# A change to a kernel

A Trainium2 kernel in raw Bass. Each change is traced through the code before it is run; then its result is given, and at the end why.

## The inputs

From the reference program:

~~~python
D_MODEL = 1024
BATCH = 1
SEQ = 256
DEPTH = 2
EPS = 1e-6
ROPE_THETA = 10000.0
D_FF = 2816
GDN_HEADS = 4
GDN_DK = 128
GDN_DV = 128
GDN_CONV = 4
GDN_CHUNK = 64
RET_HEADS = 4
RET_DK = 64
RET_DV = 128
RET_CHUNK = 64
DIL_HEADS = 4
DIL_DH = 128
DIL_PATTERNS = ((128, 1), (512, 4), (2048, 16))
DIFF_HEADS = 4
DIFF_DK = 64
DIFF_DV = 128
Q_BLOCK = 128
GDN_QK_W = GDN_HEADS * GDN_DK
GDN_V_W = GDN_HEADS * GDN_DV
GDN_CONV_W = 2 * GDN_QK_W + GDN_V_W
RET_QK_W = RET_HEADS * RET_DK
RET_V_W = RET_HEADS * RET_DV
IN0_SPLITS = (GDN_CONV_W, GDN_V_W, GDN_HEADS, GDN_HEADS, RET_QK_W, RET_QK_W, RET_V_W, RET_V_W)
IN0_W = sum(IN0_SPLITS)
MIX0_W = GDN_V_W + RET_V_W
DIL_W = DIL_HEADS * DIL_DH
DIFF_QK_W = DIFF_HEADS * 2 * DIFF_DK
DIFF_V_W = DIFF_HEADS * DIFF_DV
IN1_SPLITS = (DIL_W, DIL_W, DIL_W, DIFF_QK_W, DIFF_QK_W, DIFF_V_W)
IN1_W = sum(IN1_SPLITS)
MIX1_W = DIL_W + DIFF_V_W
MEM_LEN = 256
GROUP_WIDTH = D_MODEL // 2
D_MIX = 3 * GROUP_WIDTH
MOBA_HEAD_DIM = 64
def setup_inputs(seed=0):
    out = dict(first_inputs(seed))
    for name, value in second_inputs(seed + 1).items():
        if name != "x":
            out[name + "_2"] = value
    return out
def setup_inputs(seed=0):
    import zlib
    import numpy as np
    out = dict(_drawn_inputs(seed))
    spreads = {}
    factors = {'l0_ffn1_norm': 3.757,
     'l0_gdn_norm': 5.034,
     'l0_ffn2_norm': 6.21,
     'l1_ffn1_norm': 6.699,
     'l1_mix_norm': 3.939,
     'l1_lambda_q1': 5.287,
     'l1_lambda_k1': 7.792,
     'l1_lambda_q2': 4.146,
     'l1_lambda_k2': 7.163,
     'l1_diff_norm': 6.354,
     'l1_ffn2_norm': 8.0,
     'norm_g_2': 4.076,
     'moba_q_norm_2': 8.0,
     'moba_k_norm_2': 8.0,
     'hgrn_lb_logits_2': 3.26,
     'hgrn_o_norm_2': 6.318,
     'mem_norm_g_2': 8.0,
     'mem_q_norm_2': 8.0,
     'mem_k_norm_2': 8.0}
    for name, (base, spread) in spreads.items():
        noise = np.random.default_rng([zlib.crc32(name.encode()), seed]).standard_normal(out[name].shape)
        drawn = base * np.exp(spread * noise) if base else spread * noise
        out[name] = jnp.asarray(drawn.astype(out[name].dtype))
    for name, factor in factors.items():
        out[name] = (out[name] * factor).astype(out[name].dtype)
    return out
~~~

## The kernel

This version passes the check below. Parts that the changes do not touch are left out, as marked.

~~~python
import math
from contextlib import ExitStack
import numpy as np
import concourse.bass as bass
from concourse import mybir
F32 = mybir.dt.float32
F32R = mybir.dt.float32r
I32 = mybir.dt.int32
U32 = mybir.dt.uint32
ALU = mybir.AluOpType
ACT = mybir.ActivationFunctionType
AX = mybir.AxisListType.X
P = 128
SEQ = 256
TILES = SEQ // P
D = 1024
DC = D // P
# ... lines 18 to 28 left out
WORK = 15408
# ... lines 30 to 45 left out
SMALL = {}
_at = 0
for _name, _n in [("conv", 48), ("wab", 64), ("alog", 4), ("dt", 4), ("gdn", 1), ("diff", 1), ("lam", 4),
                  ("lb", 8), ("mq0", 1), ("mk0", 1), ("sq0", 1), ("sk0", 1), ("ho0", 1),
                  ("mq1", 1), ("mk1", 1), ("sq1", 1), ("sk1", 1), ("ho1", 1)]:
    SMALL[_name] = (_at, _n)
    _at += _n
SMALL_W = _at
def tables():
    i = np.arange(P)
    part, free = i[:, None], i[None, :]
# ... lines 57 to 74 stand in the diff
    causal = np.where(dist >= 0, 0.0, -1e38).astype(f)
    times = ((dist >= 0) & (dist <= 128)).astype(f)
    for r in (4, 16):
        times = times + ((dist >= 0) & (dist % r == 0)).astype(f)
    union = np.where(times > 0, 0.0, -1e38).astype(f)
    rel = np.concatenate([np.arange(SEQ)[None, :] - part, free - part], axis=1).astype(np.float64)
    ret = [np.where(rel >= 0, np.exp(np.maximum(rel, 0) * math.log(1 - 2.0 ** (-5 - h))), 0.0) * 0.125
           for h in range(4)]
    cos64, sin64 = rope(64)
    cos128, sin128 = rope(128)
    diag16 = (part // 16 == free // 16).astype(f)
    def below(b):
        return ((part // (2 * b) == free // (2 * b)) & (part % (2 * b) >= b) & (free % (2 * b) < b)).astype(f)
    levels = [((part // (2 * b) == free // (2 * b)) & (part % (2 * b) < b) & (free % (2 * b) >= b)).astype(f)
              for b in (64, 32, 16, 8, 4, 2, 1)]
    keep = np.ones((P, SEQ), f)
    keep[:, ::P] = 0
    half = 8
# ... lines 93 to 109 stand in the diff
    for s in sets:
        where, at_ = {}, 0
        for name, a in s:
            where[name] = (at_, a.shape[1])
            at_ += a.shape[1]
        arrays.append(np.ascontiguousarray(np.concatenate([np.asarray(a, f) for _, a in s], axis=1)))
        places.append(where)
    return arrays, places
TABLES, PLACES = tables()
TABLE_W = max(t.shape[1] for t in TABLES[1:])
RESIDUALS = {"mix0": "ffn0", "ffn1": "out0", "ffn2": "ffn1", "mix1": "ffn2", "ffn3": "out1", "final": "ffn3",
# ... lines 121 to 127 stand in the diff
    return [[(engine, kind, (units[r - lag],)) for engine, kind, lag in steps if 0 <= r - lag < len(units)]
            for r in range(len(units) + max(lag for _, _, lag in steps))]
def lagged(steps, units):
    return sum(rounds(steps, units), [])
# ... lines 132 to 153 left out
HALVED = {"split_hi": "half_hi", "split_lo": "half_lo"}
def half_split(step, part):
    e, kind, (n,) = step
    return e, HALVED[kind], (n, part)
NORM_COLS = [("pe", "cn_sum", 1), ("act", "cn_sq", 0), ("act", "cn_rstd", 1), ("dve", "cn_use", 1)]
ATTEND = [("pe", "turn_p", 2), ("pe", "scores", 0), ("pe", "attend", 3), ("act", "p_cols", 2), ("dve", "divide", 1),
# ... lines 160 to 167 stand in the diff
            -1, 0, 1, 2, 3, 4, 5, 6]
EVACUATED_BY_DVE = {("in0", k) for k in range(12)}
def late_splits_of(before):
    out = [("dve", "split_lo", (LATE[before][0] - 1,))]
    for n in range(*LATE[before]):
        out += [("act", "split_hi", (n,)), ("dve", "split_lo", (n,))]
# ... lines 174 to 179 left out
    before = RESIDUALS.get(tag)
# ... lines 181 to 191 left out
    before = RESIDUALS.get(tag, "")
# ... lines 193 to 235 left out
def delta_rounds():
# ... lines 237 to 239 left out
    out += merge(rounds(NORM_COLS, [("dq", 0), ("dq", 1), ("dk", 0), ("dk", 1)]),
                 [[("pe", "cumsum", ())], [("dve", "gc", ()), *gaps[0]], gaps[1] + decays[0], decays[1], masks[0], masks[1]])
    out += [both(("pe", "kk"), ("dve", "a_low")) + both(("dve", "a_diag")) + [("act", "silu", ("in0", 9)), ("act", "logs", ())],
            both(("pe", "turn_a"), ("dve", "base16")) + both(("pe", "kq"), ("dve", "qk_decay")),
            both(("dve", "m_first")) + both(("pe", "pow2"), ("act", "pow2_n"), ("dve", "pow2_a")), both(("pe", "pow4"), ("act", "pow4_n"), ("dve", "pow4_a")),
            both(("pe", "pow8"), ("act", "pow8_a"), ("dve", "pow8_m")), both(("pe", "pow16"), ("dve", "pow16_m"))]
    doubling = [both(("pe", "turn_m"), ("act", "t_rows"), ("pool", "corner", 0))]
# ... lines 247 to 255 stand in the diff
def delta_tail():
    o = BASE["out0"]
    pe = [("double_y", 2, 0), ("turn_again", 2, 0), ("double_y", 2, 1), ("turn_again", 2, 1), ("double", 2, 0), ("double", 2, 1), ("ret_out", 0), ("ret_out", 1), ("u", 0),
          ("cn_sum", ("ro", 0)), ("state",), ("ret_out", 2), ("from_state",), ("ret_out", 3), ("u", 1), ("cn_sum", ("ro", 1)),
          ("delta_out", 0), ("delta_out", 1), ("out_part", "out0", 0, 0, 2), ("cn_sum", ("do", 0)), ("out_part", "out0", 0, 2, 4),
          ("cn_sum", ("do", 1)), ("out_part", "out0", 0, 4, 8), ("panel", "out0", 1), ("panel", "out0", 2), ("panel", "out0", 3)]
    act = [("y", 2, 0), ("t_again", 2, 0), ("y", 2, 1), ("t_again", 2, 1), ("evacuate", "in0", 13), ("half_hi", o + 1, 0), ("half_hi", o + 1, 1), ("cn_sq", ("ro", 0)), ("v_new", 0),
# ... lines 263 to 283 left out
def paired_heads(l):
    out = [[] for _ in range(16)]
    pair = lambda p, *steps: [(e, k, ((f"moba{l}", h),)) for e, k in steps for h in (2 * p, 2 * p + 1)]
# ... lines 287 to 299 left out
    for r in range(4 + 2):
        out[8 + r] += single(r, ("dve", "mask_max"), ("act", "exp")) + single(r - 1, ("dve", "divide"))
        out[8 + r] += (single(r + 1, ("pe", "scores")) if r else []) + single(r - 1, ("pe", "turn_p"), ("act", "p_cols")) + single(r - 2, ("pe", "attend"))
    return out
def last_mixer(l):
    hgrn, ahead = hgrn_rounds(l)
    hgrn[ahead + 9] += [("act", "silu", (f"in2_{l}", 15)), ("act", "logs", ())]
    n = ahead + 9
    qk = [(f"mq{l}", 0), (f"mk{l}", 0), (f"mq{l}", 1), (f"mk{l}", 1)]
# ... lines 309 to 315 stand in the diff
    if l == 0:
        load, *stats = mem_norm(1)
        chains += [[[]] * (h + 1) + [[load]]]
# ... lines 319 to 345 left out
def order():
# ... lines 347 to 374 left out
    out += delta_tail() + [("pool", "load", ("tab2",)), ("pool", "load", ("mem0",))]
    out += ffn_steps(1) + ffn_tail(1, "ffn2") + ffn_steps(2) + ffn_tail(2, "mix1") + norm_steps("mix1") + [("dve", "lam_mul", ())]
    first, second, *others = panel_list("in1", None, 0, 4)
    out += first[:1] + [("pe", "half", ("in1", 1, 0)), ("pe", "norm_sum", ("mix1",)), ("act", "rstd", ("mix1",)), ("pe", "half", ("in1", 1, 1))]
    out += first[1:] + second[1:] + [("pe", "lam_sum", ()), ("pe", "rstd_rows", ("mix1",)), ("dve", "rstd_cols", ("mix1",))]
    out += others[0] + [("dve", "ropes_scaled", ()), ("act", "lam_exp", ()), ("dve", "lam", ())] + others[1]
# ... lines 381 to 387 stand in the diff
    out += weave(merge(ropes, heads, [[]] * 7 + norms, [[]] * 9 + [[("dve", "gate_out", (("dil", 0),))]]),
                 halves(panel_list("in1", None, 8)), BESIDE_1)
    out += late_splits("in1") + [("dve", "gate_out", (("dil", 1),))]
    out += [("pool", "load", ("tab3",)), ("pool", "load", ("pos",))] + panel_steps("out1")
# ... lines 392 to 398 left out
    for l in range(2):
# ... lines 400 to 407 left out
        beside = {0: square[:1], 1: total[:1] + square[1:], 2: total[1:] + [("dve", "f_abs", (l,))], 3: []}
# ... lines 409 to 421 left out
        for half in range(2):
            out += [("dve", "last_rows", (t, half)), ("pool", "store", (t, half))]
    return out
ORDER = order()
# ... lines 426 to 432 left out
def at(engine, kind, *args):
    return COUNT_AT[engine, kind, args]
def build(nc, x_in, mem_in, pos_in, panels, gains, small_in, tab0, tab1, tab2, tab3, out):
    with ExitStack() as ctx:
        def sb(name, shape, dt=F32):
            return ctx.enter_context(nc.sbuf_tensor(name, shape, dt))
        def sem(name):
            return ctx.enter_context(nc.semaphore(name))
# ... lines 441 to 447 left out
        pair = sb("pair", [P, 2048])
        xn = sb("xn", [P, TILES * D])
# ... lines 450 to 458 left out
        work = sb("work", [P, WORK])
        ps = ctx.enter_context(nc.psum_tensor("ps", [P, 8, 512], F32))
# ... lines 461 to 467 left out
        def tab(s, name):
            a, n = PLACES[s][name]
            return table[:, a:a + n]
        def sm(name, j=0, n=1):
            a, _ = SMALL[name]
            return small[:, a + j:a + j + n]
        def region(a, *shape):
            n = int(np.prod(shape))
            v = work[:, a:a + n]
            if len(shape) == 2:
                return v.rearrange("p (a b) -> p a b", a=shape[0])
            if len(shape) == 3:
                return v.rearrange("p (a b c) -> p a b c", a=shape[0], b=shape[1])
            return v
        def grid(ap, a):
            return ap.rearrange("p (a b) -> p a b", a=a)
        def spread(ap, n):
            return ap.rearrange("p (a b) -> p a b", a=1).broadcast_to([P, n, ap.shape[1]])
# ... lines 486 to 489 left out
        qk = region(3120, 8, SEQ)
        vc = region(5168, 4, SEQ)
        z0 = region(6192, 4, SEQ)
        rqk = region(7216, 4, SEQ)
# ... lines 494 to 504 left out
        v_beta = region(0, TILES, 4, P)
# ... lines 506 to 510 left out
        cqk = region(0, 8, SEQ)
        cv = region(2048, TILES, 512)
        dv = region(3072, TILES, 512)
        dqk = region(7168, 8, SEQ)
        km = region(0, 4, SEQ)
        vm = region(1024, TILES, 512)
        mo_qk = region(2048, 8, SEQ)
# ... lines 518 to 536 left out
        cos_a = table[:, TABLE_W - 512:TABLE_W - 256]
        sin_a = table[:, TABLE_W - 256:TABLE_W]
        ang, turns = region(5120, SEQ), region(6144, SEQ)
# ... lines 540 to 550 left out
        done = {e: sem(f"{e}_done") for e in ("pe", "act", "dve", "pool")}
        pe_done, act_done, dve_done, pool_done = (done[e] for e in ("pe", "act", "dve", "pool"))
        act_chain, dve_chain = sem("act_chain"), sem("dve_chain")
        panel_loaded = [sem(f"panel_loaded_{i}") for i in range(SLOTS)]
        panel_hi, panel_lo, panel_used = sem("panel_hi"), sem("panel_lo"), sem("panel_used")
        gate_added, gate_scaled = sem("gate_added"), sem("gate_scaled")
        silu_done, silu_scaled, up_added = sem("silu_done"), sem("silu_scaled"), sem("up_added")
        gate_read, gate_hi, gate_ready = sem("gate_read"), sem("gate_hi"), sem("gate_ready")
        first_hi, first_lo = sem("first_hi"), sem("first_lo")
        upper_hi = sem("upper_hi")
        upper_order = [a[0] for e, k, a in ORDER if (e, k) == ("act", "half_hi") and a[1] == 0]
        x_loaded = [sem(f"x_loaded_{b}") for b in range(PAIRS)]
        first_loaded = [[sem(f"first_loaded_{n}_{b}") for b in range(PAIRS - 1)] + [panel_loaded[n]] for n in (0, 1)]
        loads = ["gains", "const"] + [a[0] for e, k, a in ORDER if k == "load"]
        loaded = {n: sem(f"loaded_{n}") for n in loads}
        stored = sem("stored")
# ... lines 567 to 585 stand in the diff
        for g in range(2):
            s2 = slice(2 * g, 2 * g + 2)
            s4 = slice(4 + 2 * g, 6 + 2 * g)
            ones, ones64 = cst("ones"), cst("ones64")
            norms["dq", g] = (qk[:, s2], ones, 1.0, P ** -0.5, qk[:, s2], None, None, g, ("act", "conv_silu", g))
            norms["dk", g] = (qk[:, s4], ones, 1.0, 1.0, qk[:, s4], None, None, g, ("act", "conv_silu", 2 + g))
# ... lines 592 to 630 left out
        def score_bank(unit, m, back=False):
# ... lines 632 to 711 left out
        xn_cols = xn[:, :].rearrange("p (c t) -> p c t", c=DC)
        gain_rows = region(14384, D)[0:len(GAINS), :]
        last_use = {}
# ... lines 715 to 721 stand in the diff
            for e, kind, args in ORDER:
                if e == engine:
                    handlers[kind](*args)
# ... lines 725 to 741 left out
        def _(sp):
            sp.dma_start(const[:], tab0).then_inc(loaded["const"], 16)
            sp.dma_start(gain_rows, gains).then_inc(loaded["gains"], 16)
# ... lines 745 to 750 left out
            def load_panel(n):
# ... lines 752 to 754 left out
                if kind in ("early", "late"):
                    a = 0 if kind == "early" else D // 2
                    for m in range(2):
                        to = raw[:, s, 1024 * m:1024 * m + 1024].rearrange("p (c d) -> p c d", c=2)
                        low = panels[b + 6 * i + 3 * m + 4].rearrange("p (c d) -> p c d", c=2)
                        sp.dma_start(to, low[:, :, a:a + D // 2]).then_inc(panel_loaded[s], 16)
# ... lines 761 to 770 left out
        def _(pool):
            def load(tag):
                if tag == "tab1":
                    pool.wait_ge(panel_used, 2)
                if tag in last_use:
                    pool.wait_ge(done[last_use[tag][0]], at(*last_use[tag]))
                to, of_ = places[tag]
                pool.dma_start(to, of_).then_inc(loaded[tag], 16)
            def zero():
                nc.gpsimd.memset(raw_qkv[:, :, 0:4], 0.0)
                nc.gpsimd.memset(zero4, 0.0).then_inc(pool_done, 1)
            def corner(s, t):
                pool.wait_ge(dve_done, at("dve", "base16", t))
                pool.wait_ge(pe_done, at("pe", "double_y", s - 1, t) if s else at("pe", "pow4", t))
                nc.gpsimd.tensor_tensor(pw_n[:, t], a_low[:, t], spread(tab(1, ("e16", "e32", "e64")[s]), 4), ALU.mult).then_inc(pool_done, 1)
            def k_level(l, v):
                if v == 0:
                    pool.wait_ge(act_done, at("act", "k_gate", l))
                pool.wait_ge(act_done, at("act", "decay_f", l, v))
# ... lines 790 to 795 stand in the diff
                    pool.wait_ge(pool_done, at("pool", "add", tag, b - 1))
                nc.gpsimd.tensor_tensor(pair[:, 0:512], pair[:, 0:512], pair[:, 512 * b:512 * b + 512], ALU.add).then_inc(pool_done, 1)
            def store(t, half):
                c = slice(512 * half, 512 * half + 512)
                pool.wait_ge(dve_done, at("dve", "last_rows", t, half))
# ... lines 801 to 807 stand in the diff
                pe.matmul(o, l[0], r[0], start=start, stop=False, skip_group_check=shared)
                pe.matmul(o, l[0], r[1], start=False, stop=False, skip_group_check=shared)
                return pe.matmul(o, l[1], r[0], start=False, stop=stop, skip_group_check=shared)
            def weight(slot, c, a, n, width):
                return [w[:, slot, c * width + a:c * width + a + n] for w in (w_hi, w_lo)]
            def product(slot, bank, form, half, c, first, shared, slots=range(DC)):
                o = ps[:, bank, SEQ * half:SEQ * (half + 1)]
# ... lines 815 to 838 left out
            def up_two(slot, bank, n, j=None, step=0, slots=range(DC), tag=None, columns=range(DC)):
                if n > 1:
                    pe.wait_ge(panel_lo, of(j, n + 1, step))
                for c in columns:
                    if n < 2 and c % 2 == 0:
                        pe.wait_ge(first_lo if c < DC - 2 else panel_lo, 3 * n + c // 2 + 1 if c < DC - 2 else n + 1)
# ... lines 845 to 875 left out
            def gate_first(f, b):
# ... lines 877 to 881 left out
            def down_half(f, p, upper, g, quarters, first, last):
                n = BASE[f"ffn{f}"] + p
                for d in range(4):
                    bank = 4 * upper + d
# ... lines 886 to 897 left out
            def ffn(f):
                b, c = BASE[f"ffn{f}"], f * UPS
                for p in range(2, FFN_LOOP):
# ... lines 901 to 905 left out
                    elif kind == "up":
                        pe.wait_ge(up_added, c + i)
                        if f in (1, 2) and i == 1:
                            pe.wait_ge(act_done, at("act", "rstd", f"ffn{f}"))
# ... lines 910 to 916 left out
            def up_first(f):
                n = BASE[f"ffn{f}"] + 1
                up_two(n % SLOTS, up_bank(f, 0), n, slots=[slot_of(f"ffn{f}", i) for i in range(DC)])
            def ffn_down(f, p):
                kind, i = FFN_PARTS[p]
                c = f * UPS
                pe.wait_ge(panel_lo, BASE[f"ffn{f}"] + p + 1)
# ... lines 924 to 933 left out
            def panel(name, k, parts=(0, 1), pieces=range(DC)):
# ... lines 935 to 951 left out
                else:
# ... lines 953 to 955 left out
                    if k >= 2:
                        e, *read = evac(name, k - 2)
                        pe.wait_ge(done[e], at(e, *read))
# ... lines 959 to 966 left out
            def out_part(name, k, a, b):
                panel(name, k, pieces=range(a, b))
            def turn_gains():
                pe.wait_ge(loaded["const"], 16)
                pe.wait_ge(loaded["gains"], 16)
# ... lines 972 to 999 left out
            def norm_sum(tag):
                pe.wait_ge(pool_done, at("pool", "add", tag, PAIRS - 1))
# ... lines 1002 to 1005 left out
                pe.matmul(o, cst("ones"), pair[:, SEQ:2 * SEQ], start=False, stop=True).then_inc(pe_done, 1)
# ... lines 1007 to 1028 left out
            def cumsum():
                pe.wait_ge(dve_done, at("dve", "g"))
                pe.wait_ge(loaded["tab1"], 16)
# ... lines 1032 to 1038 left out
            def turn_v(t):
# ... lines 1040 to 1042 left out
            def turn_k():
                pe.wait_ge(dve_done, at("dve", "v_beta", 0))
                heads(ps[:, 2], lambda h: qk[:, 4 + h, tok(0)], None, turn=True).then_inc(pe_done, 1)
            def kk(t):
                pe.wait_ge(dve_done, at("dve", "cn_use", ("dk", 1)))
                heads(ps[:, delta_bank(t, 0)], lambda h: qk[:, 4 + h, tok(t)], lambda h: qk[:, 4 + h, tok(t)]).then_inc(pe_done, 1)
# ... lines 1049 to 1061 left out
            def pow8(t):
# ... lines 1063 to 1073 left out
            def kq(t):
                pe.wait_ge(act_done, at("act", "decay", t))
                heads(ps[:, 2 + t], lambda h: qk[:, 4 + h, tok(t)], lambda h: qk[:, h, tok(t)]).then_inc(pe_done, 1)
            def double_y(s, t):
                pe.wait_ge(act_done, at("act", "t_rows", t))
                pe.wait_ge(pool_done, at("pool", "corner", s, t))
# ... lines 1080 to 1090 left out
            def u(t):
# ... lines 1092 to 1095 left out
                heads(ps[:, t], lambda h: m_mat[:, t, h], lambda h: v_beta[:, t, h]).then_inc(pe_done, 1)
# ... lines 1097 to 1099 left out
            def from_state():
                pe.wait_ge(act_done, at("act", "state_copy"))
                heads(ps[:, 1], lambda h: qk[:, 4 + h, tok(1)], lambda h: state[:, h]).then_inc(pe_done, 1)
            def delta_out(g):
                pe.wait_ge(act_done, at("act", "v_new", 1))
                pe.wait_ge(dve_done, at("dve", "q_decayed"))
# ... lines 1106 to 1111 left out
            def ret_scores(h):
                pe.wait_ge(dve_done, at("dve", "rope", ("r64", 1)))
# ... lines 1114 to 1121 left out
                return pe.matmul(o if full else o[:, P:SEQ], v1, second, start=False, stop=True, skip_group_check=True)
            def ret_out(h):
                pe.wait_ge(dve_done, at("dve", "ret_decay", h))
# ... lines 1125 to 1143 stand in the diff
                if unit[0] in ("mq0", "mq1") and unit[1] == 0:
                    pe.wait_ge(dve_done, at("dve", "level_in", int(unit[0][2]), 7))
                if unit[0] == "fo":
# ... lines 1147 to 1149 left out
                pe.matmul(ps[:, bank], ones, sq[norm_index[unit] % 2], start=True, stop=True).then_inc(pe_done, 1)
            def scores(unit):
                maps, _, _, full, _, _, _, ready = atts[unit]
                pe.wait_ge(done[ready[0]], at(*ready))
# ... lines 1154 to 1159 left out
                for m, (q, k) in enumerate(maps):
                    bank = ps[:, score_bank(unit, m)]
# ... lines 1162 to 1165 left out
            def turn_p(unit):
# ... lines 1167 to 1170 left out
                p, bank = probs[:, i % 2, 0], ps[:, 2 + i % 2]
# ... lines 1172 to 1180 left out
            def attend(unit):
# ... lines 1182 to 1186 left out
                if unit[0].startswith("moba") and unit[1] == 0:
                    pe.wait_ge(dve_done, at("dve", "cn_use", ("ho" + unit[0][4:], 1)))
# ... lines 1189 to 1201 left out
            def level(l, v):
                pe.wait_ge(dve_done, at("dve", "q_level", l, v))
                pe.wait_ge(pool_done, at("pool", "k_level", l, v))
# ... lines 1205 to 1221 left out
                ins.then_inc(pe_done, 1)
            steps("pe", {"ffn": ffn, "up_first": up_first, "ffn_down": ffn_down, "panel": panel, "half": half_panel, "out_part": out_part, "gate_first": gate_first, "turn_gains": turn_gains, "turn_x": turn_x,
                         "turn_back": turn_back, "norm_sum": norm_sum, "rstd_rows": rstd_rows, "ab_mm": ab_mm, "cumsum": cumsum, "turn_v": turn_v,
# ... lines 1225 to 1231 stand in the diff
            chained = [0]
            def step(ins):
                chained[0] += 1
                ins.then_inc(act_chain, 1)
                act.wait_ge(act_chain, chained[0])
            def split_hi(n, j=None, step_=0):
# ... lines 1238 to 1242 left out
            def half_hi(n, part):
# ... lines 1244 to 1249 left out
            def first_hi_(n, b):
                c = slice(QUARTER * b, QUARTER * b + QUARTER)
                act.wait_ge(first_loaded[n][b], 16)
                nc.scalar.activation(w_hi[:, n, c], raw[:, n, c], ACT.Copy).then_inc(first_hi if b < PAIRS - 1 else panel_hi, 1)
            def ffn(f):
# ... lines 1255 to 1262 left out
            def again_hi(f, k):
                p = next(p for p, part in enumerate(FFN_PARTS) if AGAIN.get(part) == k)
                act.wait_ge(panel_used, BASE[f"ffn{f}"] + p + 1)
                kept = grid(g_kept[:, 2 * k - 2:2 * k].rearrange("p a b -> p (a b)"), 4)
                nc.scalar.activation(blocks_again(k)[:, :, 0], kept, ACT.Copy).then_inc(act_done, 1)
            def wab_hi():
                act.wait_ge(loaded["small"], 16)
                nc.scalar.activation(wab_h[:], sm("wab", 0, 64), ACT.Copy).then_inc(act_done, 1)
            def sumsq_(tag, t, half):
                act.wait_ge(loaded[tag], 16)
# ... lines 1273 to 1281 left out
            def sq_(tag, b):
                src, (e, *ready) = squared(tag, b)
                act.wait_ge(done[e], at(e, *ready))
                if tag == "ffn0":
                    act.wait_ge(dve_done, at("dve", "x_lo", tag, 2 * b + 1))
                nc.scalar.activation(grid(pair[:, 512 * b:512 * b + 512], 2), src, ACT.Square).then_inc(act_done, 1)
# ... lines 1288 to 1291 left out
            def x_hi(tag, c):
                src, (e, *ready) = column_of(tag, c)
                act.wait_ge(done[e], at(e, *ready))
# ... lines 1295 to 1302 left out
                if tag == "pre1":
                    act.wait_ge(panel_used, BASE["out2_0"] + N_OF["out2_0"] if c < 4 else BASE["mem1"] + N_OF["mem1"])
# ... lines 1305 to 1309 left out
            def evacuate(name, k):
                to, form, func = dest[name, k]
# ... lines 1312 to 1320 left out
                else:
                    nc.scalar.activation(to, src, func).then_inc(act_done, 1)
            def silu(name, k):
                e, *ready = evac(name, k)
                act.wait_ge(done[e], at(e, *ready))
# ... lines 1326 to 1328 left out
            def tap(p):
                act.wait_ge(pool_done, at("pool", "zero"))
                act.wait_ge(loaded["small"], 16)
# ... lines 1332 to 1361 left out
            def copy_back(to, bank, n=4):
                return nc.scalar.activation(to, grid(ps[:, bank], n), ACT.Copy).then_inc(act_done, 1)
# ... lines 1364 to 1369 left out
            def pow8_a(t):
                act.wait_ge(pe_done, at("pe", "pow8", t))
# ... lines 1372 to 1387 left out
            def cn_sq(unit):
                src, *_, ready = norms[unit]
                act.wait_ge(done[ready[0]], at(*ready))
                if unit[0] in ("mq0", "mq1") and unit[1] == 0:
                    act.wait_ge(dve_done, at("dve", "q_level", int(unit[0][2]), 7))
                    act.wait_ge(pool_done, at("pool", "k_level", int(unit[0][2]), 7))
                nc.scalar.activation(grid(sq[norm_index[unit] % 2], 2), src, ACT.Square).then_inc(act_done, 1)
            def cn_rstd(unit):
                _, _, inv, _, _, _, _, bank, _ = norms[unit]
                i = norm_index[unit]
                act.wait_ge(pe_done, at("pe", "cn_sum", unit))
                if i >= 2:
                    act.wait_ge(dve_done, at("dve", "cn_use", norm_list[i - 2]))
# ... lines 1401 to 1414 left out
            def p_cols(unit):
                i, full = att_index[unit], atts[unit][3]
                act.wait_ge(pe_done, at("pe", "turn_p", unit))
                if i >= 2:
                    act.wait_ge(pe_done, at("pe", "attend", att_list[i - 2]))
# ... lines 1420 to 1428 left out
            def sines():
                act.wait_ge(dve_done, at("dve", "angle"))
                nc.scalar.activation(sin_a, sin_a, ACT.Sin)
                nc.scalar.activation(cos_a, cos_a, ACT.Sin).then_inc(act_done, 1)
# ... lines 1433 to 1458 left out
        def _(dve):
            chained = [0]
            def step(ins):
                chained[0] += 1
                ins.then_inc(dve_chain, 1)
                dve.wait_ge(dve_chain, chained[0])
# ... lines 1465 to 1472 left out
            def half_lo(n, part):
# ... lines 1474 to 1482 left out
            def first_lo_(n, b):
                c = slice(QUARTER * b, QUARTER * b + QUARTER)
                if b < PAIRS - 1:
                    dve.wait_ge(first_hi, (PAIRS - 1) * n + b + 1)
                else:
                    dve.wait_ge(panel_hi, n + 1)
                tt(w_lo[:, n, c], raw[:, n, c], w_hi[:, n, c].bitcast(F32), ALU.subtract).then_inc(first_lo if b < PAIRS - 1 else panel_lo, 1)
            def split_lo(n, j=None, step_=0):
# ... lines 1491 to 1493 left out
            def ffn(f):
                b, c = BASE[f"ffn{f}"], f * UPS
                for p in range(FFN_LOOP):
                    kind, i = FFN_PARTS[p]
                    if kind == "gate":
                        a = gate_bank(f, i)
                        dve.wait_ge(panel_used, b + p + 1)
                        nc.vector.tensor_reduce(grid(gate_x, 2), ps[:, a:a + 2].rearrange("p b (k n) -> p b n k", k=2), AX, ALU.add).then_inc(gate_added, 1)
                        if i == 0:
                            dve.wait_ge(act_done, at("act", "rstd", f"ffn{f}"))
# ... lines 1504 to 1508 left out
                    elif kind == "up":
                        a = up_bank(f, i)
                        dve.wait_ge(panel_used, b + p + 1)
                        nc.vector.tensor_reduce(grid(up_x, 2), ps[:, a:a + 2].rearrange("p b (k n) -> p b n k", k=2), AX, ALU.add).then_inc(up_added, 1)
# ... lines 1513 to 1556 left out
            def scale(tag, t):
                dve.wait_ge(act_done, at("act", "row_rstd", "mem0", t))
                dve.wait_ge(loaded[tag], 16)
# ... lines 1560 to 1569 left out
            def ropes_scaled():
                dve.wait_ge(loaded["tab2"], 16)
                a, _ = PLACES[2]["cos64"]
                b, _ = PLACES[2]["cos128"]
                tt(grid(table[:, a:a + 512], 2), grid(table[:, a:a + 512], 2), rb(2), ALU.mult)
                finish(tt(grid(table[:, b:b + 512], 2), grid(table[:, b:b + 512], 2), rb(2), ALU.mult))
            def x_lo(tag, c):
                src, _ = column_of(tag, c)
# ... lines 1578 to 1580 left out
            def evacuate(name, k):
                to, _, _ = dest[name, k]
# ... lines 1583 to 1622 left out
            def q_decayed():
                finish(tt(q_dec, q_dec, qk[:, 0:4, P:SEQ], ALU.mult))
            def v_beta_(t):
                dve.wait_ge(pe_done, at("pe", "turn_v", t))
                finish(tt(v_beta[:, t], grid(ps[:, 2 + t], 4), along(beta[:, 4 * t:4 * t + 4], P), ALU.mult))
            def k_decayed():
                dve.wait_ge(pe_done, at("pe", "turn_k"))
# ... lines 1630 to 1649 left out
            def pow8_m(t):
                dve.wait_ge(pe_done, at("pe", "pow8", t))
# ... lines 1652 to 1661 left out
            def v_less():
                dve.wait_ge(pe_done, at("pe", "from_state"))
                tmp = grid(xn[:, 0:512], 4)
                step(tt(tmp, grid(ps[:, 1], 4), along(bge[:, 0:4], P), ALU.mult))
                finish(tt(v_beta[:, 1], v_beta[:, 1], tmp, ALU.subtract))
            def ret_decay(h):
                dve.wait_ge(pe_done, at("pe", "ret_scores", h))
# ... lines 1669 to 1680 stand in the diff
                step(nc.vector.tensor_copy(act_hi[:, b:b + 2], grid(y32, 2)))
                finish(tt(act_lo[:, b:b + 2], grid(y32, 2), act_hi[:, b:b + 2].bitcast(F32), ALU.subtract))
            def cn_use(unit):
                src, _, _, k, to, gate, b, _, _ = norms[unit]
                dve.wait_ge(act_done, at("act", "cn_rstd", unit))
                r = grid(rs[norm_index[unit] % 2], 2)
                if to is not None:
# ... lines 1688 to 1693 left out
            def gate_out(unit):
                gate, bank, last = gates[unit]
                dve.wait_ge(pe_done, at("pe", "attend", last))
# ... lines 1697 to 1705 left out
            def mask_max(unit):
                maps, _, _, full, mask, _, k, _ = atts[unit]
                i = att_index[unit]
                dve.wait_ge(pe_done, at("pe", "scores", unit))
                if i >= 2:
                    dve.wait_ge(pe_done, at("pe", "turn_p", att_list[i - 2]))
                for m in range(len(maps)):
                    for q, (a, b) in enumerate(spans(full)):
                        to, s = probs[:, i % 2, m, a:b], ps[:, score_bank(unit, m), a:b]
# ... lines 1715 to 1720 left out
            def divide(unit):
                maps, _, _, full, _, times, _, _ = atts[unit]
# ... lines 1723 to 1748 left out
            def angle():
                dve.wait_ge(loaded["pos"], 16)
                dve.wait_ge(loaded["tab3"], 16)
# ... lines 1752 to 1800 left out
            def gap_f(l, v):
                if v >= 2:
                    dve.wait_ge(pool_done, at("pool", "k_level", l, v - 2))
                to = dec_f[v % 2]
                if v < 7:
                    b = 64 >> v
                    split = lambda r: r.rearrange("p h (n c) -> p (h n) c", c=2 * b)
                    a_, t_ = split(fh), split(to)
# ... lines 1809 to 1814 left out
            def q_level(l, v):
                dve.wait_ge(act_done, at("act", "decay_f", l, v))
                if v >= 2:
                    dve.wait_ge(pe_done, at("pe", "level", l, v - 2))
                finish(tt(q_l[v % 2], qh, dec_f[v % 2], ALU.mult))
            def level_in(l, v):
                dve.wait_ge(pe_done, at("pe", "level", l, v))
                if v < 7:
                    a, _ = PLACES[3]["levels"]
# ... lines 1824 to 1840 left out
def kernel(**inputs):
# ... lines 1842 to 1849 left out
    def ffn(name):
# ... lines 1851 to 1898 left out
~~~

## The check

Each version is built for the chip and then run in the instruction-level simulator with its race detector on. The run must end, and the outputs must be finite and agree with the reference within bounds. A version can fail by a data race, a semaphore race, a deadlock, NaN or inf, wrong values, a read of memory that it has not written, or a refusal by the build. The simulator fills memory that was never written with NaN and refuses most reads of bytes that still belong to an earlier tile.

## Change 1, to the kernel above

~~~diff
--- before.py
+++ after.py
@@ -57,18 +57,11 @@
     f = np.float32
     upper = (part <= free).astype(f)
     strict_low = (part > free).astype(f)
-    def swap(n, half, signs=True, width=None):
-        m = np.zeros((P, P), f)
-        for g in range(0, P, n):
-            for d in range(half):
-                m[g + d + half, g + d] = -1.0
-                m[g + d, g + d + half] = 1.0
-        return m
     def rope(dim):
         inv = (np.float32(10000.0) ** (-np.arange(0, dim, 2, dtype=f) / f(dim))).astype(f)
         ang = (np.arange(SEQ, dtype=f)[None, :] * inv[:, None]).astype(f)
-        reps = P // (dim // 2)
-        return np.tile(np.cos(ang), (reps, 1)).astype(f), np.tile(np.sin(ang), (reps, 1)).astype(f)
+        reps = P // dim
+        return np.tile(np.cos(ang), (2 * reps, 1)).astype(f), np.tile(np.concatenate([-np.sin(ang), np.sin(ang)]), (reps, 1)).astype(f)
     q0 = part - free
     q1 = part + P - np.arange(SEQ)[None, :]
     dist = np.concatenate([q0, q1], axis=1)
@@ -93,17 +86,16 @@
     inv2 = (f(500000.0) ** (-np.arange(half, dtype=f) / f(half))).astype(f)
     freq = np.zeros((P, 1), f)
     for g in (0, 64):
-        freq[g:g + half, 0] = inv2
+        freq[g:g + half, 0] = -inv2
         freq[g + half:g + 2 * half, 0] = inv2
     sets = [
         [("ident", np.eye(P)), ("ones", np.ones((P, P))), ("ones64", part // 64 == free // 64),
          ("eps", np.full((P, 1), EPS)), ("one", np.ones((P, 1)))],
         [("upper", upper), ("strict", strict_low), ("diag16", diag16), ("e16", below(16)), ("e32", below(32)),
-         ("e64", below(64)), ("ret", np.concatenate(ret, axis=1)), ("cos64", cos64), ("sin64", sin64),
-         ("swap64", swap(64, 32))],
+         ("e64", below(64)), ("ret", np.concatenate(ret, axis=1)), ("cos64", cos64), ("sin64", sin64)],
         [("causal", causal), ("times", times), ("union", union), ("cos64", cos64), ("sin64", sin64),
-         ("swap64", swap(64, 32)), ("cos128", cos128), ("sin128", sin128), ("swap128", swap(128, 64))],
-        [("causal", causal), ("swapp", swap(64, 8)), ("levels", np.concatenate(levels, axis=1)),
+         ("cos128", cos128), ("sin128", sin128)],
+        [("causal", causal), ("levels", np.concatenate(levels, axis=1)),
          ("keep", keep), ("freq", freq)],
     ]
     arrays, places = [], []
@@ -121,7 +113,7 @@
              "pre1": "out2_0", "end": "out2_1"}
 DOWNS = list(RESIDUALS.values())
 LATE = {name: (BASE[name] + N_OF[name] + SLOTS - 1, min(BASE[name] + N_OF[name] + SLOTS, PANELS)) for name in DOWNS}
-UNCOUNTED = {"out_part", "half", "half_hi", "half_lo", "gate_first", "up_first", "first_hi", "first_lo", "ffn_down", "logs", "split_hi", "split_lo", "ffn", "panel", "load", "store"}
+UNCOUNTED = {"swap", "out_part", "half", "half_hi", "half_lo", "gate_first", "up_first", "first_hi", "first_lo", "ffn_down", "logs", "split_hi", "split_lo", "ffn", "panel", "load", "store"}
 PAIRS = DC // 2
 FIRST_SLOT = {"mem0": 0, "pre0": 8, "mem1": 4, "pre1": 0}
 def rounds(steps, units):
@@ -160,8 +152,7 @@
           ("dve", "mask_max", 0), ("act", "exp", 0)]
 ATTEND_TWO = ATTEND[:4] + [ATTEND[5], ATTEND[4], ATTEND[6]]
 SCORES_FIRST = [ATTEND[1], ATTEND[0]] + ATTEND_TWO[2:]
-ROPE = [("pe", "swap", 0), ("dve", "rope", 0)]
-NORM_ROPE = NORM_COLS + [("pe", "swap", 2), ("dve", "rope", 2)]
+ROPE = [("pool", "swap", 0), ("dve", "rope", 1)]
 BESIDE_0 = [0, 0, 1, 2, 2, 4, 5, 6, 7, 8, 9, 11, 13, 15, 17, 19]
 BESIDE_1 = [0, 0, 1, 1, 2, 3, 4, 5]
 BESIDE_2 = [-13, -13, -12, -12, -11, -11, -10, -10, -9, -9, -8, -8, -7, -7, -6, -6, -5, -5, -4, -4, -3, -3, -2, -2,
@@ -247,9 +238,9 @@
     for s in range(3):
         doubling += [both(("pe", "double_y", s), *([("pe", "turn_again", s)] if s else []), ("act", "y", s), *([("act", "t_again", s)] if s else [])),
                      both(("pe", "double", s), ("dve", "doubled", s), *([("pool", "corner", s + 1)] if s < 2 else []))]
-    beside = [[("pe", "turn_v", (0,)), ("pe", "turn_v", (1,)), ("dve", "v_beta", (0,)), ("dve", "v_beta", (1,))],
-              [("pe", "turn_k", ()), ("dve", "k_decayed", ()), ("pe", "swap", (("r64", 0),)), ("dve", "rope", (("r64", 0),))],
-              [("pe", "swap", (("r64", 1),)), ("dve", "q_decayed", ()), ("dve", "rope", (("r64", 1),))],
+    beside = [[("pool", "swap", (("r64", 0),)), ("pool", "swap", (("r64", 1),)), ("pe", "turn_v", (0,)), ("pe", "turn_v", (1,)), ("dve", "v_beta", (0,)), ("dve", "v_beta", (1,))],
+              [("pe", "turn_k", ()), ("dve", "k_decayed", ()), ("dve", "rope", (("r64", 0),))],
+              [("dve", "q_decayed", ()), ("dve", "rope", (("r64", 1),))],
               [(e, k, (h,)) for h in (0, 1) for e, k in (("pe", "ret_scores"), ("dve", "ret_decay"))],
               [(e, k, (h,)) for h in (2, 3) for e, k in (("pe", "ret_scores"), ("dve", "ret_decay"))]]
     return out + merge(doubling[:-2], beside)
@@ -309,7 +300,7 @@
     h = n + 7
     chains = [hgrn,
               [[]] * n + rounds(NORM_COLS, qk + [(f"ho{l}", 0), (f"ho{l}", 1)]),
-              [[]] * (n + 2) + rounds(ROPE, qk),
+              [[]] * (n + 1) + [[("pool", "still", (l,))]] + rounds(ROPE, qk),
               [[]] * h + paired_heads(l),
               [[]] * (h + 6) + [[("dve", "gate_out", ((f"moba{l}", 0),))], [], [], [("dve", "gate_out", ((f"moba{l}", 1),))]],
               [[]] * (h + 13) + [y_splits(l, 0), y_splits(l, 2)]]
@@ -381,7 +372,7 @@
     load, *stats = mem_norm(0)
     out += [s for s in stats if s[1] != "turn_x"]
     out += weave(rounds(ROPE, [("r64b", g) for g in (0, 2, 1, 3)]), panel_list("in1", None, 4, 8), range(4))
-    ropes = [[(e, k, (("r128", g),)) for g in pair for e, k, _ in ROPE] for pair in ((0, 2), (1, 3))]
+    ropes = [[("pool", "swap", (("r128", g),)) for g in (0, 2, 1, 3)]] + [[("dve", "rope", (("r128", g),)) for g in pair] for pair in ((0, 2), (1, 3))]
     heads = rounds(SCORES_FIRST, [("dif", h) for h in range(4)] + [("dil", h) for h in range(4)])
     pair = lambda *steps: [(e, k, (("fo", g),)) for e, k in steps for g in (0, 1)]
     norms = [pair(("act", "cn_sq")), pair(("pe", "cn_sum"), ("act", "cn_rstd"), ("dve", "cn_use"))]
@@ -567,19 +558,19 @@
         bank_ready = sem("bank_ready")
         def evac(name, k):
             return ("dve" if (name, k) in EVACUATED_BY_DVE else "act", "evacuate", name, k)
+        other = [region(1024 + 512 * i, 2, SEQ) for i in range(2)]
+        other_1 = [region(13312 + 512 * i, 2, SEQ) for i in range(4)]
+        other_2 = [region(5120 + 512 * i, 2, SEQ) for i in range(4)]
         ropes = {}
         for g in range(2):
-            ropes["r64", g] = (rqk[:, 2 * g:2 * g + 2], tab(1, "swap64"), tab(1, "cos64"), tab(1, "sin64"), 3 - g, evac("in0", 11))
+            ropes["r64", g] = (rqk[:, 2 * g:2 * g + 2], other[g], tab(1, "cos64"), tab(1, "sin64"), (64, 32), evac("in0", 11))
         for g in range(4):
-            ropes["r128", g] = (cqk[:, 2 * g:2 * g + 2], tab(2, "swap128"), tab(2, "cos128"), tab(2, "sin128"), 6 + g // 2,
-                                evac("in1", 4 + g))
-            ropes["r64b", g] = (dqk[:, 2 * g:2 * g + 2], tab(2, "swap64"), tab(2, "cos64"), tab(2, "sin64"), 6 + g // 2,
-                                evac("in1", g))
+            ropes["r64b", g] = (dqk[:, 2 * g:2 * g + 2], other_1[g], tab(2, "cos64"), tab(2, "sin64"), (64, 32), evac("in1", g))
+            ropes["r128", g] = (cqk[:, 2 * g:2 * g + 2], other_1[g], tab(2, "cos128"), tab(2, "sin128"), (128, 64), evac("in1", 4 + g))
             for l in range(2):
                 unit_ = ((f"mq{l}", f"mk{l}")[g // 2], g % 2)
-                ropes[unit_] = (mo_qk[:, 2 * g:2 * g + 2], tab(3, "swapp"), cos_a, sin_a, 2 + g // 2, ("dve", "cn_use", unit_))
-        rope_list = [a for e, k, a in ORDER if k == "swap"]
-        rope_index = {a[0]: i for i, a in enumerate(rope_list)}
+                ropes[unit_] = (mo_qk[:, 2 * g:2 * g + 2], other_2[g], cos_a, sin_a, (64, 8), ("dve", "cn_use", unit_))
+        swapped = {u: sem("swapped_" + u[0] + f"_{u[1]}") for u in ropes}
         def bank_of(name, k):
             return 4 + (BASE[name] + k) % 2
         norms = {}
@@ -715,7 +706,7 @@
         last_use["tab2"] = ("dve", "cn_use", ("ro", 1))
         last_use["tab3"] = last_use["pos"] = ("dve", "gate_out", ("dil", 1))
         last_use["mem0"] = ("dve", "cn_use", ("ro", 1))
-        last_use["mem1"] = ("dve", "cn_use", ("ho0", 1))
+        last_use["mem1"] = ("dve", "rope", ("mk0", 1))
         def of(j, const, step):
             return const if j is None else j * step + const
         def steps(engine, handlers):
@@ -790,6 +781,21 @@
                 if v >= 2:
                     pool.wait_ge(pe_done, at("pe", "level", l, v - 2))
                 nc.gpsimd.tensor_tensor(k_l[v % 2], k_g, dec_f[v % 2], ALU.mult).then_inc(pool_done, 1)
+            def still(l):
+                pool.wait_ge(pe_done, at("pe", "level", l, 7))
+                nc.gpsimd.memset(work[:, 5120:7168], 0.0).then_inc(pool_done, 1)
+            def swap(unit):
+                values, to, _, _, (n, half), ready = ropes[unit]
+                pool.wait_ge(done[ready[0]], at(*ready))
+                if unit[0] == "r64":
+                    pool.wait_ge(pe_done, at("pe", "pow8", 1))
+                if unit[0] == "r128":
+                    pool.wait_ge(dve_done, at("dve", "rope", ("r64b", unit[1])))
+                if unit[0][0] == "m":
+                    pool.wait_ge(pool_done, at("pool", "still", int(unit[0][2])))
+                for a in range(0, P, n):
+                    pool.dma_start(to[a:a + half], values[a + half:a + 2 * half]).then_inc(swapped[unit], 16)
+                    pool.dma_start(to[a + half:a + 2 * half], values[a:a + half]).then_inc(swapped[unit], 16)
             def add(tag, b):
                 pool.wait_ge(act_done, at("act", "sq", tag, b))
                 if b > 1:
@@ -801,7 +807,7 @@
                 pool.dma_start(out[:, t, c], x_rows[:, t, c]).then_inc(stored, 16)
                 if (t, half) == (TILES - 1, 1):
                     pool.wait_ge(stored, 16 * TILES * 2)
-            steps("pool", {"load": load, "add": add, "zero": zero, "corner": corner, "k_level": k_level, "store": store})
+            steps("pool", {"load": load, "add": add, "still": still, "swap": swap, "zero": zero, "corner": corner, "k_level": k_level, "store": store})
         @block.tensor
         def _(pe):
             def three(o, l, r, start, stop, shared=False):
@@ -1125,19 +1131,6 @@
                 pe.wait_ge(act_done, at("act", "evacuate", "in0", 13))
                 weighted(ps[:, 4 + h // 2, SEQ * (h % 2):SEQ * (h % 2) + SEQ], rv[:, 0, P * h:P * h + P], rv[:, 1, P * h:P * h + P],
                          ret_p[h][:, 0:SEQ], ret_p[h][:, SEQ:384]).then_inc(pe_done, 1)
-            def swap(unit):
-                values, matrix, _, _, bank, ready = ropes[unit]
-                pe.wait_ge(done[ready[0]], at(*ready))
-                if rope_index[unit] >= 2:
-                    pe.wait_ge(dve_done, at("dve", "rope", rope_list[rope_index[unit] - 2][0]))
-                for t_ in ("tab1", "tab2", "tab3"):
-                    if unit[0] in {"tab1": ("r64",), "tab2": ("r128", "r64b"), "tab3": ("mq0", "mk0", "mq1", "mk1")}[t_]:
-                        pe.wait_ge(loaded[t_], 16)
-                if unit[0] == "r64b":
-                    pe.wait_ge(dve_done, at("dve", "ropes_scaled"))
-                if unit[0] == "r64":
-                    pe.wait_ge(dve_done, at("dve", "k_decayed") if unit[1] else at("dve", "v_beta", 1))
-                pe.matmul(ps[:, bank], matrix, values, start=True, stop=True).then_inc(pe_done, 1)
             def cn_sum(unit):
                 src, ones, _, _, _, _, _, bank, _ = norms[unit]
                 pe.wait_ge(act_done, at("act", "cn_sq", unit))
@@ -1225,7 +1218,7 @@
                          "turn_k": turn_k, "kk": kk, "turn_a": turn_a, "pow2": pow2, "pow4": pow4, "pow8": pow8, "pow16": pow16,
                          "turn_m": turn_m, "kq": kq, "double_y": double_y, "double": double, "turn_again": turn_again, "u": u, "state": state_mm,
                          "from_state": from_state, "delta_out": delta_out, "ret_scores": ret_scores, "ret_out": ret_out,
-                         "swap": swap, "cn_sum": cn_sum, "scores": scores, "turn_p": turn_p, "attend": attend,
+                         "cn_sum": cn_sum, "scores": scores, "turn_p": turn_p, "attend": attend,
                          "lam_sum": lam_sum, "diagonal": diagonal, "level": level, "hgrn_out": hgrn_out})
         @block.scalar
         def _(act):
@@ -1669,12 +1662,14 @@
                 a, _ = PLACES[1]["ret"]
                 finish(tt(ret_p[h], ps[:, 2 + h % 2, 0:384], table[:, a + 384 * h:a + 384 * h + 384], ALU.mult))
             def rope(unit):
-                values, _, cos, sin, bank, _ = ropes[unit]
-                dve.wait_ge(pe_done, at("pe", "swap", unit))
+                values, other_, cos, sin, (n, _), _ = ropes[unit]
+                dve.wait_ge(swapped[unit], 32 * P // n)
+                if unit[0] == "r64":
+                    dve.wait_ge(loaded["tab1"], 16)
                 if unit[0][0] == "m":
                     dve.wait_ge(act_done, at("act", "sines"))
                 tmp = grid(xn[:, 512:1024], 2)
-                step(tt(tmp, grid(ps[:, bank], 2), spread(sin, 2), ALU.mult))
+                step(tt(tmp, other_, spread(sin, 2), ALU.mult))
                 step(tt(values, values, spread(cos, 2), ALU.mult))
                 finish(tt(values, values, tmp, ALU.add))
             def split_out(b):
~~~

### Trace

1. The hunks, in order.
- `tables`: the swap matrices go; `sin` becomes signed rows; `freq` becomes `-inv2` on the first half rows; table widths shrink.
- `UNCOUNTED` gains "swap". `ROPE` becomes pool swap at lag 0 and dve rope at lag 1; `NORM_ROPE` goes.
- `delta_rounds`: r64 swaps move to pool in the first `beside` round.
- `last_mixer`: a `still` at n+1, with ROPE rounds from n+2.
- `order`: four r128 swaps in one round, then ropes.
- `build`: `other` at work 1024..2048, `other_1` at 13312..15360, `other_2` at 5120..7168; one semaphore per unit; PSUM banks leave the tuples.
- `last_use["mem1"]` becomes the rope of mk0 1.
- Pool gains `still` and `swap`; PE loses `swap`; `rope` reads SBUF and waits `swapped`.

2. Does the signed sine reproduce the old matrix? Before, `m[g + d + half, g + d] = -1.0` used as lhsT gave out[g+d] = -v[g+d+half] and out[g+d+half] = v[g+d]. Now `to[a:a + half]` takes `values[a + half:a + 2 * half]`, and the first-half sine rows are -sin. For dim 64, ang has 32 rows, the concatenation 64, reps 2: 128 rows. For dim 128, reps is 1: 128 rows. Cos repeats 4 and 2 times. Signs and shapes agree.

3. What of rows outside the 16 rotated in each 64 for the last mixer? n=64, half=8: a=0 writes rows 0..7 and 8..15, a=64 writes 64..71 and 72..79. Other rows have freq 0, hence sine 0, but `tt(tmp, other_, spread(sin, 2), ALU.mult)` reads all 128 rows, and stale NaN times 0 would be NaN. `nc.gpsimd.memset(work[:, 5120:7168], 0.0)` covers exactly 5120 + 4*512 = 7168, so those rows hold zero. Negating freq leaves cosine unchanged and negates sine, provided the reduction in `angle` takes negative angles; that body is left out.

4. Table widths. tab1: six 128-wide pieces = 768, ret 1536, cos and sin 512: 2816. tab2: 1152 + 1024 = 2176. tab3: 384 + 896 + 256 + 1 = 1537. `TABLE_W` is 2816, so `cos_a` starts at 2304, clear of tab3. `ropes_scaled` relies on cos and sin adjacency, which both pairs keep.

5. Semaphore counts. For n=64 the loop runs a=0, 64, two DMAs each: 4*16 = 64, and `32 * P // n` = 64. For n=128, 2*16 = 32 against 32. `swapped` has 2+8+8 = 18 names, distinct ("r64_0" against "r64b_0"), and each unit is swapped once. The DMA page warns that an intermediate value proves nothing; here each wait is the full total of its unit's DMAs, so every transfer has landed.

6. Are the counts in `done` still aligned? "swap" is uncounted and increments no `pool_done`. `still` is counted and has `.then_inc(pool_done, 1)`. The PE swap and its increment leave together. No printed line still asks for `at("pe", "swap", ...)`.

7. r64. `ready` is `evac("in0", 11)`, on DVE since k < 12; blocks 8 to 10 precede it there. Tab1 was waited for by PE; the wait is replaced by `dve.wait_ge(loaded["tab1"], 16)`. The destination 1024..2048 is guarded by `pool.wait_ge(pe_done, at("pe", "pow8", 1))`. `v_beta` ends at 1024 and `qk` starts at 3120; other owners of 1024..2048 stand in omitted lines. In Pool's queue the swaps sit near corner(0, t); pow8 is earlier in ORDER and needs no corner, so nothing circles.

8. The removed PSUM use: does `ret_scores` lose an order on banks 2 and 3? It waits for the rope of r64 1, which follows `q_decayed`, `k_decayed` and both `v_beta` steps in DVE's queue. Those are the readers of banks 2 and 3, so the wait still covers them.

9. r64b. The PE `swap` waited on `ropes_scaled`, and that wait is gone. DVE writes the scaled table and later reads it in `rope`; the Trainium skill's VectorE page says the DRAIN does not make a same-engine read-after-write safe. Does anything intervene? Between them in DVE order stand `lam` (behind `lam_exp`), splits in `others[1]`, and the mem0 statistics. `step` makes DVE wait on its own chain count, and any such step after `ropes_scaled` completes only after it. The adjacent hazard of that page, one op directly after its producer, is absent. The bodies of `lam` and the statistics are omitted, so this is strong but not fully printed. The tab2 load is covered by DVE's own wait in `ropes_scaled`.

10. `other_1`: r64b g and r128 g share a buffer. `pool.wait_ge(dve_done, at("dve", "rope", ("r64b", unit[1])))` closes the write-after-read for g=0 through 3. The end 15360 is below WORK = 15408. It overlaps `gain_rows` (14384..15408), read by `turn_gains` long before in1. Other tenants there during in1 are in omitted lines.

11. r128 on Pool: four swaps wait for ACT evacuations in1 4..7, whose panels are woven in before. Those panels need no later Pool step. DVE ropes sit one and two rounds later, before the dil scores, which follow four dif units. No cycle.

12. `still` in Pool's queue: it waits `at("pe", "level", l, 7)`, and PE level 7 waits Pool's k_level 7. Must k_level 7 stand earlier? `cn_sum` of mq at round n+1 waits level_in 7, which waits PE level 7, so level 7 lies no later than that round and in the hgrn chain, listed first. K_level feeds it, so it stands ahead of `still`. Level 7 also bounds the DVE and Pool reads of `dec_f` and PE's reads of `q_l` and `k_l`.

13. Swap for m units: it waits `cn_use` of its unit, then `still`. The Pool-to-DMA overlap is ordered by that self wait. DVE reads the zeroed rows after `swapped`, whose increments follow `still`. `cn_use` wrote `values` on DVE, and the same chain orders that read too. The final in-place write follows the DMA's read, because `swapped` is full.

14. mem1: does dropping the wait on `cn_use` of ho0 1 lose it? That step is unit 5 at lag 1 from n: round n+6. The rope of mk0 1 is unit 3 at lag 1 from n+2: also n+6, with the norm chain listed before it. So the rope is later on DVE and covers both. The load stands at h+1 = n+8, after every swap on Pool.

15. Mixer 1 reuses 5120..7168: `still(1)` waits level (1, 7), far downstream of mixer 0's ropes and the mem1 norm. `scores` starts from n+7, after the last rope round n+6.

16. Operand legality: the DVE inputs `other_` and sine are SBUF from partition 0; the memset touches SBUF only; the Pool DMA is a plain copy at one dtype with partitions in dim 0.

17. Weighing. No printed line gives a failure. The residual risks are the dropped `ropes_scaled` wait, first tenants of 1024 and 13312, and range reduction of negative angles, all in omitted lines. The riskiest new access is the read of all `other_2` rows, closed by the `still` memset and the wait before the DMAs. The forecast is a pass.

Verdict before the run: it passes the check (chance of passing: 73 in 100).

### Result

The version passed the check. It also gave the right result on a Trainium2 chip.

## Why change 1 passed

A near version failed with a data race:

~~~text
RaceCondition: Single-core race (core 0)
WRITE(xn) without proper synchronization with prior op WRITE(xn) that updates loaded_mem1 to 16, but this WRITE only waited on loaded_mem1 >= 0. The prior op is SDMA packets on SWDGE queue 0 (qPoolDynamic) engines 0,1,2,3,4,5,6,7,8,9,10,11,12,13,14,15 (#54 on engine 0).
Prior Instruction I-748 :  PL DMACopy wait:S[dve_done]>=262 out=[dt.float32@xn_set:[[2048, 128], [1, 2048]]] in=[dt.float32@mem_in_set:[[2048, 128], [1, 2048]]] queue=qPoolDynamic mode=Copy oob_is_err=True cce_op=AluOpType.bypass single_packet=False ant_dge_precooked=False  update:S[loaded_mem1]+=16
[cut]
~~~

From that version to this one:

~~~diff
--- before.py
+++ after.py
@@ -707,5 +707,5 @@
         last_use["tab3"] = last_use["pos"] = ("dve", "gate_out", ("dil", 1))
         last_use["mem0"] = ("dve", "cn_use", ("ro", 1))
-        last_use["mem1"] = ("dve", "cn_use", ("ho0", 1))
+        last_use["mem1"] = ("dve", "rope", ("mk0", 1))
         def of(j, const, step):
             return const if j is None else j * step + const
~~~

The fragile place is the scratch of `rope`: `tmp = grid(xn[:, 512:1024], 2)`. The near version's message shows the mem1 load filling `xn`, 2048 elements on 128 partitions, so its destination includes that scratch.

Before the change `ROPE` had lag 0. The unit ("mk0", 1), index 3 from n+2, ran its rope at n+5, ahead of `cn_use` of ("ho0", 1), index 5 plus lag 1 at n+6. Waiting for that `cn_use` therefore covered the rope. Change 1 sets `("dve", "rope", 1)`, so the rope falls in n+6 too, and the rope chain is listed after the norm chain.

With the old `last_use`, the load could start while the rope was still to write `xn`. The message names I-748, which waits `dve_done` >= 262, and a later `xn` write that waited only for `loaded_mem1` >= 0. The second instruction is not named; likely it is the rope's `tmp` write. The new line `last_use["mem1"] = ("dve", "rope", ("mk0", 1))` holds the load until the last mixer-0 rope is done.

The rule is from the code and the message: where one wait alone holds a reload, as here, it must name a step that covers every earlier user of the buffer, here the last user in engine order or a later step. The kernel ran right on the chip; no chip run of the near version is shown.

The trace in hindsight. Step 14 decided it: its rounds (n+6 for both, load at n+8) recount correctly, and the rope does follow `cn_use`. It asked only whether the old wait was still covered; it missed that the rope itself writes `xn`, which made the edit necessary. Step 17 ranked the `other_2` zeroing highest instead.

Step 8 is false in one detail: it counts `q_decayed` among the readers of banks 2 and 3, though its printed operands show no PSUM; its conclusion does not depend on that. Steps 3, 7, 9, 10, 11 and 15 lean on omitted lines, and step 14 on the unseen `merge`.

The pass settles, for this simulator run, the doubts on negative angles, tenants of 1024 and 13312, and the dropped `ropes_scaled` wait; the chip run shows right results, not the absence of every hazard.

To carry over. When a step moves to a later round, recheck each buffer reload whose wait names one "last use": the moved step's scratch may now be used after it.
